# A change to a kernel

A Trainium2 kernel in raw Bass. Each change is traced through the code before it is run; then its result is given, and at the end why.

## The inputs

From the reference program:

~~~python
D_MODEL = 1024
BATCH = 1
SEQ = 256
DEPTH = 2
CHUNK = 64
N_A_LAYERS = DEPTH // 2
N_B_LAYERS = DEPTH - N_A_LAYERS
EPS = 1e-6
MA_HEADS = 8
MA_QK = 64
MA_V = D_MODEL // MA_HEADS
MA_CONV = 4
MA_QK_COLS = 2 * MA_HEADS * MA_QK
MA_PROJ = MA_QK_COLS + 2 * D_MODEL + 2 * MA_HEADS
SB_HEADS = 16
SB_DIM = D_MODEL // SB_HEADS
SB_BLOCK = 128
PEER_HEADS = 8
PEER_NKEYS = 128
PEER_EXPERTS = PEER_NKEYS * PEER_NKEYS
PEER_QDIM = 256
PEER_TOPK = 16
PEER_BLOCK = 128
PLE_DIM = 256
N_MIXERS = 2
D_FF = 2816
FFN_HALF = 0.5
MLA_HEADS = 16
MLA_Q_RANK = 512
MLA_KV_RANK = 256
MLA_NOPE = 64
MLA_ROPE = 32
MLA_V = 64
ROPE_THETA = 10000.0
FOX_HEADS = 16
FOX_HEAD_DIM = 64
Q_BLOCK = 128
N_MLA_LAYERS = (DEPTH + N_MIXERS - 1) // N_MIXERS
N_FOX_LAYERS = DEPTH // N_MIXERS
_drawn_inputs = setup_inputs
def setup_inputs(seed=0):
    out = dict(first_inputs(seed))
    for name, value in second_inputs(seed + 1).items():
        if name != "x":
            out[name + "_2"] = value
    return out
def setup_inputs(seed=0):
    import zlib
    import numpy as np
    out = dict(_drawn_inputs(seed))
    spreads = {}
    factors = {'ada_b': 3.315,
     'norm_mix_g': 6.409,
     'norm_ffn_g': 4.495,
     'ma_hnorm_g': 7.991,
     'kv_ada_b': 8.0,
     'kv_norm_g': 8.0,
     'k_norm_g': 8.0,
     'sb_q_norm_g': 8.0,
     'mla_g_q_lat_2': 3.612,
     'mla_g_qn_2': 3.76,
     'mla_g_kn_2': 3.477,
     'fox_g_qn_2': 3.949,
     'fox_g_kn_2': 3.056,
     'g_ple_2': 5.648}
    for name, (base, spread) in spreads.items():
        noise = np.random.default_rng([zlib.crc32(name.encode()), seed]).standard_normal(out[name].shape)
        drawn = base * np.exp(spread * noise) if base else spread * noise
        out[name] = __import__('jax').numpy.asarray(drawn.astype(out[name].dtype))
    for name, factor in factors.items():
        out[name] = (out[name] * factor).astype(out[name].dtype)
    return out
~~~

## The kernel

This version passes the check below. Parts that the changes do not touch are left out, as marked.

~~~python
import math
from contextlib import ExitStack
import numpy as np
import concourse.bass as bass
from concourse import mybir
F32 = mybir.dt.float32
F32R = mybir.dt.float32r
I32 = mybir.dt.int32
U32 = mybir.dt.uint32
ALU = mybir.AluOpType
ACT = mybir.ActivationFunctionType
AX = mybir.AxisListType
P = 128
S = 256
NT = S // P
D = 1024
KD = D // P
TW = 512
# ... lines 19 to 21 left out
MH, MQK, MV = 8, 64, 128
SH, SD = 16, 64
# ... lines 24 to 40 left out
def build(nc, d):
    ctx = ExitStack()
    with ctx:
# ... lines 44 to 60 left out
        WHF = nc.alloc_sbuf_tensor_at("sb_w_hi_whole", [P, RING * UNIT], F32, offset=wh_at)
# ... lines 62 to 67 left out
        own_column = sb("own_column", [P, 32, 32])
        ident = sb("ident", [P, P])
        ones = sb("ones", [P, P])
        after = sb("after", [P, P])
# ... lines 72 to 77 left out
        ccol = sb("ccol", [P, KD])
        ss = sb("ss", [P, 64])
# ... lines 80 to 87 left out
        gain_cols = sb("gain_cols", [P, 108])
# ... lines 89 to 94 left out
        ARENA = 18432
        arena_at = nc.sbuf_base
        A = sb("arena", [P, ARENA])
        AR = nc.alloc_sbuf_tensor_at("sb_arena_r", [P, ARENA], F32R, offset=arena_at)
        PS = ctx.enter_context(nc.psum_tensor("ps", [P, 8, TW], F32))
        def part(start, *shape, of=None):
            n = int(np.prod(shape))
            assert start + n <= ARENA, (start, shape)
            v = (A if of is None else of)[:, start:start + n]
            if len(shape) == 2:
                v = v.rearrange("p (a b) -> p a b", b=shape[1])
            elif len(shape) == 3:
                v = v.rearrange("p (a b c) -> p a b c", b=shape[1], c=shape[2])
            elif len(shape) == 4:
                v = v.rearrange("p (a b c e) -> p a b c e", b=shape[1], c=shape[2], e=shape[3])
            return v
# ... lines 111 to 121 stand in the diff
                return MOD[:, at_:at_ + TW], c % 12 in (2, 3, 8, 9)
            return KVMOD[:, (c - 24) * TW:(c - 23) * TW], c >= 26
        STAGES = []
        def stage(kind, **kw):
            kw["kind"] = kind
            kw["n"] = len(STAGES)
            STAGES.append(kw)
        gains = []
        def norm(src, width, gain, shift=None, scale=None, dst=None, ada=()):
            gains.append((gain, width))
            stage("norm", ada=ada, src=src, width=width, gain=len(gains) - 1, shift=shift, scale=scale,
                  dst=dst or (lambda t: H[:, t, 0:width]))
        def turn(jobs):
            stage("turn", jobs=jobs)
        def linear(name, kc, tiles, width, out, fetch=None, root=None, soft=False, x=XT, of=None):
            stage("linear", weights=name, kc=kc, tiles=tiles, width=width, out=out, fetch=fetch, root=root, soft=soft,
# ... lines 138 to 140 left out
        def headnorm(heads, hd, *sides, times=None, ada=()):
            stage("headnorm", heads=heads, hd=hd, sides=sides, gain=len(gains), times=times, ada=ada)
            gains.extend((gain, heads * hd if times is not None else hd) for _, gain, _ in sides)
        column_gains = []
# ... lines 145 to 149 left out
        def model_prep(gain, soft=True, row=False):
            prep((lambda t: X[:, t, :], KD, gain, 0, 0), soft=soft, row=row)
        def model_norm(gain, shift=None, scale=None, ada=()):
            norm(lambda t: X[:, t, :], D, gain, shift, scale, ada=ada)
# ... lines 154 to 160 left out
        def ffn(name, gain, soft=True):
            model_prep(gain, soft=soft, row=True)
            stage("ffn", weights=name, soft=True)
        model_norm("norm_mix_g0", mod(0), mod(1), ada=(2, 3, 0, 1))
        m_qk, m_conv = part(0, 8, S), part(2048, 8, S)
        m_v = part(4096, NT, MH, MV + 1)
        m_o = part(6160, NT, D)
        m_h = part(8208, NT, D)
        stage("linearT", weights="ma_w_qk", tiles=2, dst=m_qk, soft=True)
        stage("mixer_in", soft=True, ada=(4, 5, 6, 7), sources=[("ma_w_g", n) for n in range(2)] +
# ... lines 171 to 182 stand in the diff
        stage("weave", loads=loads * NT, gain=len(gains), soft=True)
        gains.append(("norm_ffn_g1", D))
        def embed(i):
            model_prep(f"g_ple{i}")
            e_g, e_p = part(0, NT, D), part(2048, NT, 256)
            e_pT = part(2560, 2, S, of=AR), part(3072, 2, S, of=AR)
            linear(f"ple_gate{i}", KD, 2, TW, lambda t, j: ("sigmoid", e_g[:, t, j * TW:(j + 1) * TW]),
                   fetch=(f"p{i}", e_p, e_pT, i + 1), root=0, soft=True)
            linear(f"ple_proj{i}", 2, 2, TW,
                   lambda t, j: ("residual", X[:, t, j * TW:(j + 1) * TW], e_g[:, t, j * TW:(j + 1) * TW]),
                   soft=True, x=e_pT, of=STAGES[-1])
# ... lines 194 to 201 left out
        linear("mla_w_in", KD, 2, 400, copy_to(a_z, 400), root=0, soft=True)
# ... lines 203 to 237 left out
        back_loaded = [sem("back_loaded0"), sem("back_loaded1")]
# ... lines 239 to 259 left out
        SEM = {n: sem(n) for n in names}
# ... lines 261 to 326 left out
        for st in STAGES:
# ... lines 328 to 331 left out
            st["units"] = {"linear": st.get("tiles", 0) * st.get("kc", 0) // 2,
                           "linearT": st.get("tiles", 0) * KD // 2, "mixer_in": 18, "queries": 16,
                           "ffn": 3 * FB, "mla_in": 14, "fox_in": 25}.get(st["kind"], 0)
# ... lines 335 to 339 left out
        for st, after_ in zip(STAGES, STAGES[1:] + [{}]):
# ... lines 341 to 343 left out
        for n, st in enumerate(STAGES):
# ... lines 345 to 369 left out
        for st in STAGES[1:]:
            groups.append(groups[-1] + (not st.get("soft")))
        def at(st, name, n=0):
# ... lines 373 to 409 left out
        def picking(t, score, cand, hot, rest, h0=0, heads=PH):
            at_ = [0]
# ... lines 412 to 469 left out
        w_gains = WHF[:, 4096:4224]
# ... lines 471 to 524 left out
        gains_loaded = sem("gains_loaded")
        f_diag = part(17408, NT, P)
        def used(pos, turn=0):
            return RING + pos + 1 + turn * RING
        def split_hi(act, st, q, turn=0):
# ... lines 530 to 537 left out
        def upper_part(act, st, q, turn=0):
# ... lines 539 to 542 left out
        def split_lo(dve, st, q, turn=0):
# ... lines 544 to 546 left out
        def lower_part(eng, e, st, q, turn=0):
# ... lines 548 to 553 left out
        def _(sp):
# ... lines 555 to 567 left out
            for st in STAGES:
                units, pos = st["units"], st["unit0"]
                if st["kind"] == "queries":
                    sp.dma_start(A[:, 15488:15488 + 2 * PK], d["sub_keys0"][0]).then_inc(keys_loaded, 16)
# ... lines 572 to 599 left out
        def _(pool):
# ... lines 601 to 618 left out
            pool.affine_select(out=ident[:, :], in_=ident[:, :], compare_op=ALU.not_equal, fill=1.0,
# ... lines 620 to 622 left out
            pool.affine_select(out=after[:, :], in_=ones[:, :], compare_op=ALU.is_gt, fill=0.0,
# ... lines 624 to 626 left out
            pool.affine_select(out=upto[:, :], in_=ones[:, :], compare_op=ALU.is_ge, fill=0.0,
                               base=0, pattern=[[1, P]], channel_multiplier=-1)
            pool.affine_select(out=causal[:, :], in_=causal[:, :], compare_op=ALU.is_ge, fill=-MASKED,
                               base=P, pattern=[[-1, S]], channel_multiplier=1)
            pool.drain().then_inc(consts_ready, 1)
            def own_columns():
                pool.memset(own_column[:, :, :], 0.0)
                pool.drain()
# ... lines 635 to 663 stand in the diff
                    pool.sem_inc(SEM["claimed"], 1)
                for r in range(8 * PSLOTS):
                    w, n = r // PSLOTS, r % PSLOTS
                    layer, t, kind = window(w)
                    if r == 0:
# ... lines 669 to 676 left out
                    if r == 12:
                        claim("gains_turned", 1)
                    if r == 2 * PSLOTS:
                        claim("row_spread", len(KEPT))
# ... lines 681 to 700 left out
            def queries(st):
# ... lines 702 to 715 left out
            for st in STAGES:
                if st["kind"] == "weave":
                    weave(st)
                elif st["kind"] == "mla_in":
                    mla_in(st)
                elif st["kind"] == "fox_in":
                    fox_in(st)
                elif st["kind"] == "queries":
                    queries(st)
                elif st.get("next"):
                    for q in range(st["next"]["split_before"]):
                        lower_part(pool, nc.gpsimd, st["next"], q)
# ... lines 728 to 736 stand in the diff
            hidden(0, 0)
            with eng.Fori(0, (FB - 2) // 2) as i:
                for b in range(2):
                    for q in range(3):
# ... lines 741 to 745 left out
        def _(pe):
            mm, tr = nc.tensor.matmul, nc.tensor.transpose
# ... lines 748 to 750 left out
            def keep_warm(products, bank=7):
                for _ in range(products):
                    mm(PS[:, bank, :], warm[:, 0:P], warm[:, :], start=True, stop=True)
# ... lines 754 to 828 left out
            def products(st, n):
                pairs = spare_banks(st)
                bank = pairs[n % len(pairs)][0]
                if n >= len(pairs):
                    pe.wait_ge(SEM["parts_ready"], at(st, "parts_ready", n - len(pairs) + 1))
                for u in range(KD // 2):
                    product(st, n, u, bank)
            def product(st, n, u, bank):
# ... lines 837 to 839 left out
                for k in range(2):
                    kk = 2 * u + k
# ... lines 842 to 845 left out
            def whole(st, n):
                pairs = spare_banks(st)
                if n >= len(pairs):
                    pe.wait_ge(SEM["whole_taken"], at(st, "whole_taken", n - len(pairs) + 1))
                pe.wait_ge(SEM["parts_ready"], at(st, "parts_ready", n + 1))
                k, c = SUMS + CHUNKS, st["ada"][n]
                mm(PS[:, pairs[n % len(pairs)][1], :], groups_sum[0:k, c:c + 1].to_broadcast([k, P]), PARTIAL[0:k, n % 2, :],
                   start=True, stop=True).then_inc(SEM["whole_ready"], 1)
# ... lines 854 to 1038 left out
            def headnorm(st):
                modulations(st)
            def turn(st):
                transposes(st, st["jobs"])
            def norm(st):
# ... lines 1044 to 1049 left out
                if not st["ada"]:
                    keep_warm(4)
            def mlstm(st):
                q_of = lambda h: m_conv[(h % 2) * MQK:(h % 2 + 1) * MQK, h // 2, :]
                k_of = lambda h: m_conv[(h % 2) * MQK:(h % 2 + 1) * MQK, MH // 2 + h // 2, :]
                def scores(h):
# ... lines 1056 to 1058 left out
                    mm(PS[:, b, 0:S], ident[0:MH, h:h + 1].to_broadcast([MH, P]), g_m[0:MH, :],
                       start=True, stop=True).then_inc(SEM["decay_spread"], 1)
                    mm(PS[:, 2 + b, 0:S], k_of(h)[:, 0:P], q_of(h), start=True, stop=True)
                    mm(PS[:, 2 + b, S:S + P], k_of(h)[:, P:S], q_of(h)[:, P:S], start=True, stop=True
                       ).then_inc(SEM["scores_ready"], 1)
                scores(0)
                for h in range(MH):
                    if h + 1 < MH:
                        scores(h + 1)
                    if 0 < h <= len(st["ada"]):
                        whole(st, h - 1)
                    if h < len(st["ada"]):
                        products(st, h)
                    b = h % 2
                    pe.wait_ge(SEM["probs_ready"], at(st, "probs_ready", h + 1))
                    if h >= 2:
                        pe.wait_ge(SEM["pv_taken"], at(st, "pv_taken", h - 1))
                    mm(PS[:, 4 + b, 0:MV + 1], m_p[:, b, 0:P], m_v[:, 0, h, :], start=True, stop=True)
                    mm(PS[:, 4 + b, 256:256 + MV + 1], m_p[:, b, P:S], m_v[:, 0, h, :], start=True, stop=False)
                    mm(PS[:, 4 + b, 256:256 + MV + 1], m_p[:, b, S:S + P], m_v[:, 1, h, :], start=False, stop=True
                       ).then_inc(SEM["pv_ready"], 1)
            def queries(st):
                def bank_clear(n):
                    if 8 <= n < 12:
                        pe.wait_ge(SEM["turned_taken1"], at(st, "turned_taken1", n - 5))
                    elif 12 <= n < 14:
                        pe.wait_ge(SEM[f"score_out{n - 12}"], at(st, f"score_out{n - 12}", 1))
                    elif n >= 14:
                        pe.wait_ge(SEM["turned_taken0"], at(st, "turned_taken0", n - 5))
                def key_products(t, b0, bank):
                    for b in range(b0, b0 + 8):
                        for n, (a, c) in enumerate(PASSES):
                            ins = mm(PS[:, bank + (b - b0) // 4, (b % 4) * P:(b % 4 + 1) * P],
# ... lines 1092 to 1096 left out
                for q in range(16):
                    j, u = divmod(q, 4)
                    w = [x.rearrange("p (k n) -> p k n", n=TW) for x in unit_of(st, q)]
                    for b in range(4):
# ... lines 1101 to 1109 left out
                        elif u == 3:
# ... lines 1111 to 1117 left out
                products(st, 0)
# ... lines 1119 to 1121 left out
                for n in range(1, len(st["ada"])):
                    products(st, n)
                    whole(st, n - 1)
                whole(st, len(st["ada"]) - 1)
            def weave(st):
                def gather(w, k):
                    layer, t, kind = window(w)
# ... lines 1129 to 1141 stand in the diff
                            mm(PS[:, 3, :], ident[:, 32 * r:32 * r + 1].to_broadcast([P, P]), KEPT_ROWS[:, :], start=True, stop=True
                               ).then_inc(SEM["row_spread"], 1)
                    if kind == 0:
                        if k == 8:
                            pe.wait_ge(SEM["picked"], at(st, "picked", (0, 1, 3, 5)[w // 2]))
                            tr(PS[:, 2, 0:P], EXPERTF[:, t, :], ident[:, :]).then_inc(SEM["list_turned"], 1)
                        return
                    if k == 0:
                        pe.wait_ge(SEM["weights_ready"], w // 2 + 1)
                        tr(PS[:, 2, P:2 * P], WEIGHTS[:, t, :], ident[:, :]).then_inc(SEM["weights_turned"], 1)
# ... lines 1152 to 1157 left out
                    for c in range(2):
                        for g in range(TICK):
                            ins = mm(PS[32 * g:32 * g + 32, c, :], WIDE[:, k, g, :],
# ... lines 1161 to 1164 left out
                def chain(t):
                    turns, cols, units = 14 * t, 12 * t, st["unit0"] + len(st["loads"]) // NT * t
# ... lines 1167 to 1176 left out
                    def column(x=w_xT):
                        nonlocal cols, units
                        pe.wait_ge(SEM["tile_taken"], turns)
                        if cols >= 3:
                            pe.wait_ge(SEM["col_taken"], cols - 2)
                        for u in range(4):
                            pe.wait_ge(w_loaded[units % RING], (units // RING + 1) * 16)
# ... lines 1184 to 1189 left out
                    def scores(g):
# ... lines 1191 to 1197 left out
                        for b in range(t, -1, -1):
                            for pair in range(HG // 2):
                                for odd in range(2):
                                    rows, at_ = slice(odd * SD, odd * SD + SD), (pair * (t + 1) + b) * P
# ... lines 1202 to 1279 left out
                    pe.wait_ge(w_loaded[units % RING], (units // RING + 1) * 16)
# ... lines 1281 to 1405 left out
        def _(act):
# ... lines 1407 to 1412 left out
            act.dma_start(ccol[:, :], d["c"]).then_inc(cond_loaded, 16)
# ... lines 1414 to 1419 left out
            f(ccol[:, :], ccol[:, :], ACT.Silu).then_inc(SEM["cond_ready"], 1)
            act.dma_start(bias8[0:MH, :], d["ma_b_if"]).then_inc(inputs_loaded, 16)
# ... lines 1422 to 1434 left out
            def prep(st):
# ... lines 1436 to 1439 left out
                for p in st["parts"]:
                    for c in range(p["chunks"]):
                        act.wait_ge(SEM["chunk_turned"], at(st, "chunk_turned", n + 1))
                        f(XT[0][:, p["xt"] + c, :], PS[:, st["bank0"] + n % 4, n // 4 * S:(n // 4 + 1) * S], ACT.Copy,
                          scale=gain_cols[:, p["gain"] + c:p["gain"] + c + 1]).then_inc(SEM["chunk_hi"], 1)
# ... lines 1445 to 1454 left out
            def roots_spread(st, bank):
                if st["row_of"]:
                    act.wait_ge(SEM["rs_spread"], at(st["row_of"], "rs_spread", 1))
                    f(rs_row[:, :], PS[:, bank, 0:S], ACT.Copy).then_inc(SEM["row_ready"], 1)
# ... lines 1459 to 1510 left out
            def log_sigmoid_in(m, pre, a, e):
# ... lines 1512 to 1515 left out
                f(e[0:m, :], e[0:m, :], ACT.Ln, bias=1.0).then_inc(SEM["log_out"], 1)
# ... lines 1517 to 1554 left out
            def taken(st, jobs):
                n = 0
                for _, chunks, width, dst in jobs:
                    for t in range(NT):
                        for c0 in range(0, chunks, 4):
                            if n % 2 == 0 or isinstance(dst, tuple):
                                c1 = min(c0 + 4, chunks)
                                act.wait_ge(SEM["turned"], at(st, "turned", n + 1))
                                f((dst[0] if isinstance(dst, tuple) else dst)[0:width, c0:c1, t * P:(t + 1) * P],
                                  PS[0:width, n % 8, 0:(c1 - c0) * P].rearrange("p (a b) -> p a b", b=P),
                                  ACT.Copy).then_inc(SEM["turned_taken0"], 1)
# ... lines 1566 to 1573 left out
            def norm(st):
# ... lines 1575 to 1580 left out
                for t in range(NT):
                    f(st["dst"](t), st["src"](t), ACT.Square, accum_out=ss[:, t:t + 1])
                    act.drain()
                    f(rms[:, t:t + 1], ss[:, t:t + 1], ACT.Sqrt, scale=1.0 / w, bias=eps[:, 0:1]
# ... lines 1585 to 1588 left out
            def headnorm(st):
                if st["gain"] + 1 < len(gains):
                    load_gain(st["gain"] + 1)
                n, m = st["heads"] * st["hd"], NT * st["heads"]
                src = st["sides"][0][0]
                for t in range(NT):
                    f(H[:, t, 0:n], heads_of(src, t, n), ACT.Square).then_inc(SEM["sq_ready"], 1)
                act.wait_ge(SEM["sum_ready"], at(st, "sum_ready", NT))
                f(rms[:, 0:m], ss[:, 0:m], ACT.Sqrt, scale=1.0 / st["hd"], bias=eps[:, 0:1]).then_inc(SEM["rms_ready"], 1)
                modulations(st)
            def mlstm(st):
                act.wait_ge(SEM["rowsT_ready"], at(st, "rowsT_ready"))
                f(m_floor, PS[:, 5, 0:NT * MH].rearrange("p (a b) -> p a b", b=MH), ACT.Exp
                  ).then_inc(SEM["floor_ready"], 1)
                for h in range(MH):
                    act.wait_ge(SEM["exponent_ready"], at(st, "exponent_ready", h + 1))
                    f(m_w[:, h % 2, :], m_w[:, h % 2, :], ACT.Exp).then_inc(SEM["exp_ready"], 1)
                    if h < len(st["ada"]):
                        part_of(st, h)
                    if 0 < h <= len(st["ada"]):
                        modulated(st, h - 1)
            def tile_in_psum(t):
                for c in range(2):
                    ins = f(PS[:, c, :], H[:, t, c * TW:(c + 1) * TW], ACT.Copy)
                ins.then_inc(SEM["h_in_psum"], 1)
            def gains_in():
                row = 0
                for name, n in column_gains:
                    act.dma_start(w_gains[row:row + n, :], d[name].rearrange("(k p) -> k p", p=P)
                                  ).then_inc(gains_loaded, 16)
                    row += n
                for name in ("k_norm_g", "sb_q_norm_g"):
                    for c in range(2):
                        act.dma_start(w_gains[row:row + 1, c * SD:(c + 1) * SD], d[name].unsqueeze(0)
                                      ).then_inc(gains_loaded, 16)
                    row += 1
                for name, n in WOVEN_GAINS:
                    act.dma_start(w_gains[row:row + n, :], d[name].rearrange("(k p) -> k p", p=P)
                                  ).then_inc(gains_loaded, 16)
                    row += n
# ... lines 1629 to 1635 stand in the diff
            def queries(st):
                def query_taken(n):
                    if n % 4 == 3:
                        act.wait_ge(unit_used, used(st["unit0"] + n))
                    else:
                        act.wait_ge(SEM["bank_ready"], at(st, "bank_ready", n // 4 * 3 + n % 4 + 1))
                    src = PS[:, QUERY_BANK[n], 0:S]
                    if n >= 8:
                        f(QUERY_RAW[:, n, :], src, ACT.Copy)
                    f(QUERY[0][:, n, :], src, ACT.Copy).then_inc(SEM["turned_taken0"], 1)
                def scores_taken(half, bank, b):
                    act.wait_ge(SEM["scored"], at(st, "scored", 2 * half + bank % 2 + 1))
                    return f(SCORE[:, b:b + 4, :], PS[:, bank, :].rearrange("p (a b) -> p a b", b=P), ACT.Copy)
# ... lines 1649 to 1655 left out
                f(KEYS[0], KEYS_RAW, ACT.Copy).then_inc(SEM["sub_hi"], 1)
# ... lines 1657 to 1681 left out
            def part_of(st, n):
                act.wait_ge(unit_used, used(chunk_at(st, n, 3)))
                if n >= 2:
                    act.wait_ge(SEM["whole_ready"], at(st, "whole_ready", n - 1))
                pairs = spare_banks(st)
                f(PARTIAL[0:SUMS, n % 2, :], PS[0:SUMS, pairs[n % len(pairs)][0], :], ACT.Copy).then_inc(SEM["parts_ready"], 1)
            def modulated(st, n):
                pairs = spare_banks(st)
                c = st["ada"][n]
                dst, is_scale = modulation(c)
                rows = slice(0, P)
                if c in KEPT:
                    rows = slice(32 * KEPT.index(c), 32 * KEPT.index(c) + 1)
                    dst = KEPT_ROWS[rows, :]
                act.wait_ge(SEM["whole_ready"], at(st, "whole_ready", n + 1))
                f(dst, PS[rows, pairs[n % len(pairs)][1], :], ACT.Copy, bias=1.0 if is_scale else 0.0
                  ).then_inc(SEM["whole_taken"], 1)
            def modulations(st, first=0, end=None):
                end = len(st["ada"]) if end is None else end
                for n in range(first, end):
                    part_of(st, n)
                    if n > first:
                        modulated(st, n - 1)
                if end > first:
                    modulated(st, end - 1)
            def weave(st):
# ... lines 1708 to 1710 left out
                def gather(w, k):
                    layer, t, kind = window(w)
                    if w == 0 and k == 4:
                        act.wait_ge(SEM["gains_turned"], 1)
                        f(gain_cols[:, 0:70], PS[:, 3, 0:70], ACT.Copy)
# ... lines 1716 to 1729 stand in the diff
                            act.wait_ge(SEM["row_spread"], r + 1)
                            f(modulation(c)[0], PS[:, 3, :], ACT.Copy).then_inc(SEM["row_moved"], 1)
                    if kind == 0 and k == 0 and w:
                        if w == 4:
                            act.wait_ge(SEM["normed"], 2)
                        elif w == 6:
# ... lines 1736 to 1743 left out
                def chain(t):
                    turns, cols, units = 14 * t, 12 * t, st["unit0"] + len(st["loads"]) // NT * t
                    def stats(n):
                        act.wait_ge(SEM["x_ready"], 2 * t + n + 1)
                        f(H[:, t, :], X[:, t, :], ACT.Square, accum_out=ss[:, ROOT:ROOT + 1])
# ... lines 1749 to 1751 left out
                    def taken(dst, jobs=2, gain=1.0):
                        nonlocal turns
                        for b in range(jobs):
                            act.wait_ge(SEM["tile_turned"], turns + 1)
                            f(dst[:, 4 * b:4 * b + 4, :], PS[:, 3 + turns % 2, :].rearrange("p (a b) -> p a b", b=P),
                              ACT.Copy, scale=gain).then_inc(SEM["tile_taken"], 1)
                            turns += 1
                    def moved_in(dst, which, b, turn_):
                        for c in range(4):
                            scale, shift = moved(4 * b + c)[which]
                            ins = f(dst[:, 4 * b + c, :], PS[:, 3 + turn_ % 2, c * P:(c + 1) * P], ACT.Identity,
                                    scale=scale, bias=shift)
                        return ins
                    def column(dst):
                        nonlocal cols, units
                        units += 4
                        act.wait_ge(unit_used, used(units - 1))
                        if dst is not None:
                            f(dst, PS[:, 5 + cols % 3, :], ACT.Copy).then_inc(SEM["col_taken"], 1)
                        cols += 1
                    def soft(g):
# ... lines 1773 to 1778 left out
                        f(x, x, ACT.Ln, bias=1.0).then_inc(SEM["soft_ready"], 1)
# ... lines 1780 to 1814 left out
                    for g in range(4):
# ... lines 1816 to 1822 left out
                        f(H[:, t, g * 256:(g + 1) * 256], PS[:, 7, 0:256], ACT.Copy).then_inc(SEM["values_taken"], 1)
# ... lines 1824 to 1843 left out
                    for b in range(4):
                        if b == 3:
                            act.wait_ge(unit_used, used(units))
# ... lines 1847 to 1856 left out
            def block_taken(st, n, t, dst, root):
# ... lines 1858 to 1862 left out
                f(dst, src, ACT.Copy, scale=tok_rs[:, 2 * root + t:2 * root + t + 1]).then_inc(SEM[f"bank_free{t}"], 1)
            def heads_taken(st, first, dst, width, gain, groups=8):
                for n in range(first, first + groups, 2):
                    act.wait_ge(SEM["turned"], at(st, "turned", n + 1))
                    t, h0 = n % 8 // 4, n % 4 * 4
                    f(dst[0:width, h0:h0 + 4, t * P:(t + 1) * P],
                      PS[0:width, n % 4, :].rearrange("p (a b) -> p a b", b=P), ACT.Copy,
                      scale=gain_cols[0:width, gain:gain + 1]).then_inc(SEM["turned_taken0"], 1)
# ... lines 1871 to 1875 left out
            def mla_in(st):
# ... lines 1877 to 1896 left out
                for t in range(NT):
                    ins = f(rms[:, t * AH:(t + 1) * AH], ss[:, t * AH:(t + 1) * AH], ACT.Sqrt, scale=1.0 / MLA_D,
                            bias=pe_bias[:, t:t + 1])
# ... lines 1900 to 1916 left out
                f(rms[:, 32:64], ss[:, 32:64], ACT.Sqrt, bias=eps_of[:, 0:1]).then_inc(SEM["rms_ready"], 1)
                load_table(ACT.Exp)
                exps(STAGES[st["n"] + 1], 0)
            def fox_in(st):
# ... lines 1921 to 1934 left out
                f(rms[:, 0:32], ss[:, 0:32], ACT.Sqrt, scale=1.0 / FOX_D, bias=eps[:, 0:1]).then_inc(SEM["rms_ready"], 1)
# ... lines 1936 to 1946 left out
                f(f_q[:, :, :, FOX_D:FOX_D + 1], ss[:, 32:64].rearrange("p (t h o) -> p t h o", t=NT, o=1), ACT.Sqrt,
                  bias=eps_of[:, 1:2]).then_inc(SEM["rms_ready"], 1)
# ... lines 1949 to 1989 left out
            def ffn(st):
                def hidden(fb, i):
# ... lines 1992 to 1994 left out
                    if fb == FB - 1:
                        act.wait_ge(unit_used, used(st["unit0"] + 3 * fb - 1))
                        f(f_low[:, b, 0, :], PS[:, 2 * b, S:2 * S], ACT.Copy).then_inc(SEM["hidden_low"], 1)
                    else:
                        act.wait_ge(unit_used, used(st["unit0"] + (1 if fb == 0 else 3 * fb), i))
                        f(f_low[:, b], PS[:, 2 * b:2 * b + 2, S:2 * S], ACT.Copy).then_inc(SEM["hidden_low"], 1)
                    act.wait_ge(SEM["hidden_gate"], at(st, "hidden_gate", fb + 1) + 2 * i)
                    f(f_gate[:, b, :], f_gate[:, b, :], ACT.Silu).then_inc(SEM["hidden_silu"], 1)
                    if fb == FB - 1:
                        act.wait_ge(unit_used, used(st["unit0"] + 3 * fb))
                        f(f_low[:, b, 1, :], PS[:, 2 * b + 1, S:2 * S], ACT.Copy).then_inc(SEM["hidden_low"], 1)
                    act.wait_ge(SEM["hidden_raw"], at(st, "hidden_raw", fb + 1) + 2 * i)
                    f(f_hidden[0][:, b, :], f_raw[:, b, :], ACT.Copy).then_inc(SEM["hidden_hi"], 1)
                ffn_schedule(act, lambda q, i: split_hi(act, st, q, i), hidden)
                ahead(st)
            parts = dict(prep=prep, norm=norm, linear=linear, linearT=linearT, mixer_in=mixer_in, mlstm=mlstm,
                         headnorm=headnorm, turn=turn, queries=queries,
# ... lines 2012 to 2022 left out
        def _(dve):
# ... lines 2024 to 2082 left out
            def linear(st):
# ... lines 2084 to 2087 left out
                for j in range(st["tiles"]):
# ... lines 2089 to 2092 left out
                    for t in range(NT):
                        what, dst, *gate = st["out"](t, j)
                        if what == "residual" or (what == "copy" and t == 1):
# ... lines 2096 to 2108 left out
                            elif gate[0] is None:
                                tt(dst, dst, src, ALU.add).then_inc(SEM["x_added"], 1)
                            else:
# ... lines 2112 to 2115 left out
                                tt(dst, dst, tmp, ALU.add).then_inc(SEM["x_added"], 1)
# ... lines 2117 to 2151 left out
            def mixer_in(st):
# ... lines 2153 to 2171 left out
                for q in range(1, 16):
# ... lines 2173 to 2179 left out
                    if q == 14:
                        dve.wait_ge(SEM["rowsT_ready"], at(st, "rowsT_ready", 1))
                        cp(m_rT, PS[:, 4, 0:NT * MH].rearrange("p (a b) -> p a b", b=MH)).then_inc(SEM["rows_taken"], 1)
# ... lines 2183 to 2202 left out
            def norm(st):
# ... lines 2204 to 2222 left out
                for c in range(0 if st["n"] else 2):
                    dve.wait_ge(SEM["whole_taken"], at(st, "whole_taken", 3 + c))
                    cols = slice(c * TW, (c + 1) * TW)
# ... lines 2226 to 2232 left out
            def headnorm(st):
                heads, hd, times = st["heads"], st["hd"], st["times"]
                n, m, src = heads * hd, NT * heads, st["sides"][0][0]
                for t in range(NT):
                    dve.wait_ge(SEM["sq_ready"], at(st, "sq_ready", t + 1))
                    v.tensor_reduce(out=ss[:, t * heads:(t + 1) * heads],
                                    in_=H[:, t, 0:n].rearrange("p (h e) -> p h e", e=hd), axis=AX.X, op=ALU.add
                                    ).then_inc(SEM["sum_ready"], 1)
                r = rs[:, 0:m]
                dve.wait_ge(SEM["rms_ready"], at(st, "rms_ready", 1))
                v.reciprocal(r, rms[:, 0:m])
                dve.drain()
                for t in range(NT):
                    x = heads_of(src, t, n).rearrange("p (h e) -> p h e", e=hd)
                    tt(x, x, r[:, t * heads:(t + 1) * heads].unsqueeze(2).to_broadcast([P, heads, hd]), ALU.mult)
                dve.drain()
                gain_wait(st)
                for t in range(NT):
                    x = heads_of(src, t, n)
                    tt(x, x, GAIN[:, st["gain"] % 2, 0:n], ALU.mult)
                dve.drain()
                for t in range(NT):
                    x = heads_of(src, t, n)
                    tt(x, x, times[:, t, :], ALU.mult)
            def mlstm(st):
                def exponent(h):
                    b = h % 2
                    dve.wait_ge(SEM["decay_spread"], at(st, "decay_spread", h + 1))
                    for s in range(2):
                        cols = slice(0, S) if s == 0 else slice(S, S + P)
# ... lines 2263 to 2362 left out
            def queries(st):
# ... lines 2364 to 2377 left out
                dve.wait_ge(SEM["back_ready"], len(BACKGROUND))
# ... lines 2379 to 2385 left out
            def weave(st):
# ... lines 2387 to 2423 left out
                def last_mix_in():
                    dve.wait_ge(SEM["mix_free"], 4 * PSLOTS)
                    for c in range(2):
                        cols = slice(c * TW, (c + 1) * TW)
                        tt(H[:, 1, cols], PS[:, c, :], mod(5)[:, cols], ALU.mult)
                        dve.drain()
                        tt(X[:, 1, cols], X[:, 1, cols], H[:, 1, cols], ALU.add).then_inc(SEM["x_ready"], 1)
                def mix_in(t, layer):
# ... lines 2432 to 2435 left out
                    tt(X[:, t, :], X[:, t, :], H[:, t, :], ALU.add).then_inc(SEM["x_ready"], 1)
                def chain(t):
# ... lines 2438 to 2443 left out
                    def norm(shift, scale):
# ... lines 2445 to 2452 left out
                        tt(h, h, shift, ALU.add).then_inc(SEM["normed"], 1)
# ... lines 2454 to 2502 left out
                    for j in range(2):
                        dve.wait_ge(unit_used, used(st["unit0"] + len(st["loads"]) // NT * t + 24 + 4 * j + 3))
                        cols = slice(j * TW, (j + 1) * TW)
# ... lines 2506 to 2582 left out
            def mla_in(st):
# ... lines 2584 to 2594 left out
                for t in range(NT):
                    sums(st, t + 1, H[:, t, :], ss[:, t * AH:(t + 1) * AH], NOPE).then_inc(SEM["sum_ready"], 1)
# ... lines 2597 to 2619 left out
            def fox_in(st):
# ... lines 2621 to 2629 left out
                for t in range(NT):
                    sums(st, t + 1, H[:, t, :], ss[:, t * AH:(t + 1) * AH], FOX_D).then_inc(SEM["sum_ready"], 1)
# ... lines 2632 to 2641 left out
                for t in range(NT):
                    sums(st, 3 + t, H[:, t, :], ss[:, 32 + t * AH:48 + t * AH], FOX_D).then_inc(SEM["sum_ready"], 1)
# ... lines 2644 to 2710 left out
            def ffn(st):
# ... lines 2712 to 2738 left out
                for c in range(2):
# ... lines 2740 to 2743 left out
                    for t in range(NT):
                        x = X[:, t, c * TW:(c + 1) * TW]
                        stt(x, PS[:, 4 + 2 * t + c, :], 0.5, x, ALU.mult, ALU.add).then_inc(SEM["x_added"], 1)
            parts = dict(prep=prep, norm=norm, linear=linear, linearT=linearT, mixer_in=mixer_in, mlstm=mlstm,
                         headnorm=headnorm, turn=lambda st: taken(st, st["jobs"]), queries=queries,
# ... lines 2749 to 2839 left out
~~~

## The check

Each version is built for the chip and then run in the instruction-level simulator with its race detector on. The run must end, and the outputs must be finite and agree with the reference within bounds. A version can fail by a data race, a semaphore race, a deadlock, NaN or inf, wrong values, a read of memory that it has not written, or a refusal by the build. The simulator fills memory that was never written with NaN and refuses most reads of bytes that still belong to an earlier tile.

## Change 1, to the kernel above

~~~diff
--- before.py
+++ after.py
@@ -111,11 +111,10 @@
         PARTIAL = part(14464, 2, TW)
         CHUNKS = 28
         SUMS = 97
-        BACKGROUND = (24, 25, 26, 27, 12, 13, 14, 15)
-        EARLY_CHUNKS = 6
-        KEPT = (18, 19, 20, 21)
-        BACK_SLOT = [part(16384 + 1024 * n, 2, TW) for n in range(2)]
-        BACK_TMP = own_column[:, :, :].rearrange("p a b -> p (a b)")
+        BACKGROUND = (24, 25, 26, 27)
+        KEPT = (18, 19)
+        BACK_SLOT = [A[:, 16384 + 1024 * n:17408 + 1024 * n] for n in range(2)]
+        BACK_SUM = own_column[:, :, :].rearrange("p a b -> p (a b)")
         def modulation(c):
             if c < 24:
                 at_ = c % 12 * TW
@@ -171,12 +170,12 @@
               [("ma_w_vo", n) for n in range(16)])
         STAGES[-2]["ahead"] = STAGES[-1]
         STAGES[-1]["split_before"] = 2
-        stage("mlstm", ada=(8, 9, 10, 11, 18, 19))
-        headnorm(MH, MV, (m_h, "ma_hnorm_g", 1.0), times=m_o, ada=(20, 21))
+        stage("mlstm", ada=(8, 9, 10, 11, 12, 13, 14, 15))
+        headnorm(MH, MV, (m_h, "ma_hnorm_g", 1.0), times=m_o, ada=(18, 19))
         turn([(lambda t, k: m_h[:, t, k * P:(k + 1) * P], KD, P, XT)])
         linear("ma_w_out", KD, 2, TW, residual(mod(2)), soft=True)
         model_norm("norm_ffn_g0", mod(3), mod(4), ada=(16, 17))
-        stage("queries", weights="peer_w_q0", ada=(22, 23), soft=True)
+        stage("queries", weights="peer_w_q0", ada=(20, 21, 22, 23), soft=True)
         loads = [("kv_w", n, UNIT) for n in range(16)] + [("sb_w_q", n, UNIT) for n in range(8)] + \
                 [("sb_w_out", n, UNIT) for n in range(8)] + [("peer_w_q1", n, UNIT) for n in range(16)] + \
                 [("sub_keys1", 0, 2 * PK)]
@@ -635,29 +634,28 @@
                 pool.affine_select(out=own_column[:, :, :], in_=own_column[:, :, :], compare_op=ALU.not_equal, fill=1.0,
                                    base=0, pattern=[[1, 32], [-1, 32]], channel_multiplier=0)
                 pool.drain().then_inc(consts_ready, 1)
-            def background(first, end):
+            def background():
+                units = 4 * len(BACKGROUND)
                 def load(n):
-                    c, u = BACKGROUND[n // 4], n % 4
-                    pool.dma_start(BACK_SLOT[n % 2], d["ada_w1"][4 * (c - 12) + u].rearrange("p (k n) -> p k n", n=TW)
-                                   ).then_inc(back_loaded[n % 2], 16)
-                for n in range(4 * first, 4 * first + 2):
+                    pool.dma_start(BACK_SLOT[n % 2], d["ada_w1"][4 * (BACKGROUND[0] - 12) + n]).then_inc(back_loaded[n % 2], 16)
+                for n in range(2):
                     load(n)
-                for n in range(4 * first, 4 * end):
-                    total = modulation(BACKGROUND[n // 4])[0]
+                for n in range(units):
+                    u, slot = n % 4, BACK_SLOT[n % 2]
                     pool.wait_ge(back_loaded[n % 2], 16 * (n // 2 + 1))
-                    for k in range(2):
-                        kk = n % 4 * 2 + k
-                        pool.tensor_scalar(BACK_TMP[:, k * TW:(k + 1) * TW] if kk else total, BACK_SLOT[n % 2][:, k, :],
-                                           ccol[:, kk:kk + 1], None, ALU.mult)
+                    by_row = lambda x: x.rearrange("p (k n) -> p k n", n=TW)
+                    pool.tensor_tensor(by_row(slot if u else BACK_SUM), by_row(slot),
+                                       ccol[:, 2 * u:2 * u + 2].unsqueeze(2).to_broadcast([P, 2, TW]), ALU.mult)
                     pool.drain()
-                    if n + 2 < 4 * end:
+                    if u:
+                        pool.tensor_tensor(BACK_SUM, BACK_SUM, slot, ALU.add)
+                        pool.drain()
+                    if n + 2 < units:
                         load(n + 2)
-                    for k in range(2):
-                        if n % 4 + k:
-                            pool.tensor_tensor(total, total, BACK_TMP[:, k * TW:(k + 1) * TW], ALU.add)
-                            pool.drain()
-                    if n % 4 == 3:
-                        pool.sem_inc(SEM["back_ready"], 1)
+                    if u == 3:
+                        pool.tensor_tensor(modulation(BACKGROUND[n // 4])[0], BACK_SUM[:, 0:TW], BACK_SUM[:, TW:2 * TW],
+                                           ALU.add)
+                        pool.drain().then_inc(SEM["back_ready"], 1)
             def weave(st):
                 def claim(name, count):
                     pool.wait_ge(SEM[name], count)
@@ -728,9 +726,7 @@
                 if st["n"] == 0:
                     pool.wait_ge(SEM["h_ready"], at(st, "h_ready", NT))
                     pool.wait_ge(SEM["cond_ready"], 1)
-                    background(0, EARLY_CHUNKS)
-                elif st["kind"] == "turn":
-                    background(EARLY_CHUNKS, len(BACKGROUND))
+                    background()
         def ffn_schedule(eng, unit, hidden):
             for q in range(5):
                 unit(q, 0)
@@ -1129,13 +1125,16 @@
                     if w == 0 and k == 4:
                         pe.wait_ge(SEM["whole_taken"], at(st, "whole_taken"))
                         pe.wait_ge(SEM["back_ready"], len(BACKGROUND))
-                        pe.wait_ge(gains_loaded, 16 * (len(column_gains) + 14))
+                        pe.wait_ge(gains_loaded, 16 * (len(column_gains) + 12))
                         for n, x in enumerate((mod(1), KVMOD[:, D:2 * D], mod(0), KVMOD[:, 0:D])):
                             for k_ in range(KD):
-                                mm(PS[:, 3, 128 + KD * n + k_:129 + KD * n + k_], x[:, k_ * P:(k_ + 1) * P], ones[:, 0:1],
-                                   start=True, stop=True)
+                                column, cols = PS[:, 3, 128 + KD * n + k_:129 + KD * n + k_], slice(k_ * P, (k_ + 1) * P)
+                                if n % 2:
+                                    mm(column, x[:, cols], ones[:, 0:1], start=True, stop=True)
+                                else:
+                                    tr(column, x[0:1, cols], ident[0:1, 0:1])
                         tr(PS[0:64, 3, 160:164], w_head_gains[0:4, :], ident[0:4, 0:4])
-                        tr(PS[:, 3, 0:120], w_gains[0:120, :], ident[0:120, 0:120]).then_inc(SEM["gains_turned"], 1)
+                        tr(PS[:, 3, 0:104], w_gains[0:104, :], ident[0:104, 0:104]).then_inc(SEM["gains_turned"], 1)
                     if w == 0 and k == 5:
                         for r in range(len(KEPT)):
                             pe.wait_ge(SEM["row_moved"], r + 1)
@@ -1629,7 +1628,7 @@
                 row_of_bias = row
                 for row, name in enumerate(("fox_g_qn", "fox_g_kn", "mla_g_qn", "mla_g_kn")):
                     act.dma_start(w_head_gains[row:row + 1, :], d[name][0:64].unsqueeze(0)).then_inc(gains_loaded, 16)
-                for name, first in (("ada_b1", D), ("kv_ada_b", D), ("ada_b1", 0), ("kv_ada_b", 0)):
+                for name, first in (("kv_ada_b", D), ("kv_ada_b", 0)):
                     act.dma_start(w_gains[row_of_bias:row_of_bias + KD, :],
                                   d[name][first:first + D].rearrange("(k p) -> k p", p=P)).then_inc(gains_loaded, 16)
                     row_of_bias += KD
@@ -1716,14 +1715,18 @@
                         f(gain_cols[0:64, 70:74], PS[0:64, 3, 160:164], ACT.Copy)
                         f(gain_cols[:, 74:76], PS[:, 3, 70:72], ACT.Copy)
                         f(ss[:, 0:16], PS[:, 3, 72:88], ACT.Copy)
-                        f(ss[:, 16:32], PS[:, 3, 88:104], ACT.Copy, bias=1.0)
-                        f(ss[:, 32:48], PS[:, 3, 104:120], ACT.Copy)
+                        f(ss[:, 16:24], PS[:, 3, 88:96], ACT.Copy, bias=1.0)
+                        f(ss[:, 24:32], PS[:, 3, 96:104], ACT.Copy)
+                        f(gain_cols[:, 92:100], PS[:, 3, 144:152], ACT.Copy)
                         act.drain()
-                        for n in range(4 * KD):
-                            f(gain_cols[:, 76 + n:77 + n], PS[:, 3, 128 + n:129 + n], ACT.Identity, bias=ss[:, 16 + n:17 + n])
+                        for n in range(KD):
+                            f(gain_cols[:, 76 + n:77 + n], PS[:, 3, 128 + n:129 + n], ACT.Copy, scale=ss[:, n:n + 1])
+                            for m in range(2):
+                                at_, own = 84 + 16 * m + n, 16 + KD * m + n
+                                f(gain_cols[:, at_:at_ + 1], PS[:, 3, 52 + at_:53 + at_], ACT.Identity, bias=ss[:, own:own + 1])
                         act.drain().then_inc(SEM["row_moved"], 1)
-                        for n in range(2 * KD):
-                            f(gain_cols[:, 76 + n:77 + n], gain_cols[:, 76 + n:77 + n], ACT.Copy, scale=ss[:, n:n + 1])
+                        for n in range(KD):
+                            f(gain_cols[:, 84 + n:85 + n], gain_cols[:, 84 + n:85 + n], ACT.Copy, scale=ss[:, KD + n:KD + n + 1])
                         act.drain()
                     if w == 0 and k == 5:
                         for r, c in enumerate(KEPT):
~~~

### Trace

1. Hunks, in order.
 - Layout: `BACKGROUND` shrinks from 8 chunks to (24..27), `KEPT` to (18, 19). `EARLY_CHUNKS` goes, `BACK_SLOT` becomes flat [P, 1024] and `BACK_TMP` becomes `BACK_SUM`.
 - Stages: `mlstm` gets eight ada chunks (8..15) instead of six, `headnorm` gets (18, 19), `queries` gets (20..23).
 - Pool `background`: one pass over 16 units, two slots, semaphores `back_loaded0/1` and `back_ready`.
 - Pool driver: one call at stage 0, none at `turn`.
 - PE weave: gains count 14 to 12, transposes for mod(1)/mod(0), `w_gains` rows 120 to 104.
 - ACT `gains_in`: four bias names become two.
 - ACT weave: new column arithmetic on `gain_cols`, `ss` and PSUM bank 3.

2. Slots. `A[:, 16384 + 1024 * n:17408 + 1024 * n]` gives 16384:17408 and 17408:18432, which end at ARENA = 18432. These are the bytes that `part(16384 + 1024 * n, 2, TW)` gave, since 2*512 = 1024. `BACK_SUM` is 32*32 = 1024 wide, equal to the [P, 1024] operand. Name check: the printed uses of `EARLY_CHUNKS` and `BACK_TMP` are all removed. The space is unchanged.

3. Background by hand. n = 0, u = 0: wait `back_loaded0` >= 16; `BACK_SUM` = slot0 * ccol[:, 0:2] broadcast; drain; load(2) into slot 0. n = 1: wait `back_loaded1` >= 16; slot1 is multiplied in place by ccol[:, 2:4]; drain; `BACK_SUM` += slot1; drain; load(3). n = 3: the sum is formed, load(5) starts, then the two halves are added into modulation(24)[0] and the drain increments `back_ready`.
 Could load(n + 2) overwrite a slot still being read? The `pool.drain()` before it closes that for both branches of u. n = 15: u = 3, no load, `back_ready` reaches 4, and the waits use `len(BACKGROUND)` = 4. One load is outstanding per semaphore, so the wait 16*(n//2+1) has one meaning.
 The DRAM index is 4*(24-12)+n = 48..63, the same units as before for chunks 24..27. Operands are all SBUF, legal for GpSimd. At n = 4, `BACK_SUM` is rewritten after the drain of n = 3. This closes.

4. Who now produces chunks 12..15? The `mlstm` stage, through `products`, `part_of`, `whole` and `modulated`. PE runs `for h in range(MH)` with MH = 8 and `if 0 < h <= len(st["ada"]): whole(st, h - 1)`, then `if h < len(st["ada"]): products(st, h)`.
 Old trips, len 6: products at h = 0..5, whole(0) at h = 1 up to whole(5) at h = 6. Six of each.
 New trips, len 8: h = 0 gives products(0). h = 1 gives whole(0), products(1). h = 4 gives whole(3), products(4). h = 7 gives whole(6), products(7). whole(7) would need h = 8, which `range(MH)` does not reach.
 Does anything after the loop issue it? The PE body ends with the `pv_ready` matmul and the next printed line is `def queries(st):`, with no omission marked between. `queries` by contrast closes with its own `whole(st, len(st["ada"]) - 1)`.

5. The same question for ACT. `if h < len(st["ada"]): part_of(st, h)` runs for 0..7; `if 0 < h <= len(st["ada"]): modulated(st, h - 1)` runs for 0..6. The next printed line is `def tile_in_psum(t)`. So modulated(7) is absent too. The stage gives eight `parts_ready` but seven `whole_ready` and seven `whole_taken`. Chunk 15, slot 15 % 12 = 3, columns 1536:2048 of MOD, keeps chunk 3 of the earlier layer.

6. What do the counters do with the missing increment? `at(st, name, n)` is a stage base plus n; its table is in lines left out. In `modulated` every stage waits `at(st, "whole_ready", n + 1)`, and the generic user `modulations` makes one of each per entry of `st["ada"]`, so the natural count for a stage is len(ada). On that reading the base after `mlstm`, call it B, counts eight from `mlstm`, while the real value is B - 1.
 The case that the table counts what was really issued would give finite but stale scale columns instead. The passing code's six were equal under both readings, so they do not decide.

7. Follow the first reading into `headnorm`, ada (18, 19). PE: whole(0) raises `whole_ready` to B, whole(1) to B + 1, provided its own wait on `whole_taken` is not needed. If `spare_banks` has one pair, whole(1) waits for `whole_taken` at base + 1, while ACT waits for whole(1): an immediate cycle.
 With two or more pairs: ACT part_of(0), part_of(1), then modulated(0) waits B + 1, met by whole(1). Then modulated(1) waits B + 2. The next PE increments are in the `norm_ffn_g0` stage with ada (16, 17), after `turn` and `linear`.
 The `turn` job has dst XT, a tuple in the code, so `taken` on ACT moves every group: `if n % 2 == 0 or isinstance(dst, tuple)`. ACT is stuck in `modulations` before it, so XT is never written and the `linear` products cannot have their operand. PE therefore does not reach the next `whole`, and ACT does not move. A cycle.

8. Even if some schedule got past that, weave has `pe.wait_ge(SEM["whole_taken"], at(st, "whole_taken"))`, the total over earlier stages, and it would be one short.

9. Could a data race come first? `whole_ready` is incremented by PE alone and the late wait makes ACT read later, not earlier. PE transposes into a bank whose whole sum ACT has not taken could conflict, if the omitted lines of `transposes` have no wait on `whole_taken`; those lines are not printed. PARTIAL slot 1 of the missing whole(7) is simply overwritten by a later part, with no reader in flight.

10. Remaining hunks. Gains: two DMAs fewer, 14 to 12; rows 2*8 = 16 fewer, 120 to 104. Both agree. PSUM columns: n = 0 at 128:136, 1 at 136:144, 2 at 144:152, 3 at 152:160. ACT reads 52+at_: m = 0 gives 136+n, m = 1 gives 152+n. Both are the KV columns, and 16+8m+n lies in ss 16:32. gain_cols 76..107 fits 108.
 `tr(column, x[0:1, cols], ident[0:1, 0:1])` takes one row of 128 to a [128, 1] column; fp32 writes one 4-byte word, and the Trainium skill's PSUM page describes the pairing only for narrower elements. That transposing leaves `first_mm` bits cleared is harmless, since nothing accumulates in that bank here. The two scale groups: 76+n uses ss[n], 84+n uses ss[8+n], matching the old order.

11. Weighing. The background rewrite and the column arithmetic hold. The fault is the eighth `mlstm` chunk: the one-step-delayed `whole`/`modulated` needs h = 8. Under len(ada) counts this stalls ACT in `headnorm`, PE behind it, on every schedule. Stale scales for layer 1 come second, if the omitted table counted otherwise; a bank race is a weaker third. The forecast is a hang.

Verdict before the run: it deadlocks (chance of passing: 4 in 100).

### Result

The version deadlocked.

~~~text
DeadlockException: Deadlock detected!
simulate(): machine quiescent with 40 timeline(s) still parked — deadlock:
  core 0 I-1161: parked on SemWait { wait: SyncWait { sync_type: semaphore, id: 121, ant_name: Some("hi_ready"), wait_mode: sem_ge_imm, wait_value: Some(27), wait_reg: None }, receive_overhead_ns: 35 }
  core 0 I-13369: parked on SemWait { wait: SyncWait { sync_type: semaphore, id: 197, ant_name: Some("whole_ready"), wait_mode: sem_ge_imm, wait_value: Some(18), wait_reg: None }, receive_overhead_ns: 8 }
  core 0 I-15205: parked on SemWait { wait: SyncWait { sync_type: semaphore, id: 100, ant_name: Some("stage_done"), wait_mode: sem_ge_imm, wait_value: Some(9), wait_reg: None }, receive_overhead_ns: 11 }
  core 0 I-261: parked on SemWait { wait: SyncWait { sync_type: semaphore, id: 120, ant_name: Some("unit_used"), wait_mode: sem_ge_imm, wait_value: Some(105), wait_reg: None }, receive_overhead_ns: 0 }
  core 0 I-7173: parked on SemWait { wait: SyncWait { sync_type: semaphore, id: 100, ant_name: Some("stage_done"), wait_mode: sem_ge_imm, wait_value: Some(9), wait_reg: None }, receive_overhead_ns: 29 }
[cut]
~~~

## Trying a fix

Steps 4 to 7 found this. `whole_ready` parked at 18 fits 4 + 4 + 8 + 2: `modulated(1)` in `headnorm`, based on eight sums from `mlstm`, which issues seven. The repair must issue `whole` and `modulated` for the eighth chunk after their loops.

~~~diff
--- before.py
+++ after.py
@@ -1074,4 +1074,5 @@
                     mm(PS[:, 4 + b, 256:256 + MV + 1], m_p[:, b, S:S + P], m_v[:, 1, h, :], start=False, stop=True
                        ).then_inc(SEM["pv_ready"], 1)
+                whole(st, MH - 1)
             def queries(st):
                 def bank_clear(n):
@@ -1607,4 +1608,5 @@
                     if 0 < h <= len(st["ada"]):
                         modulated(st, h - 1)
+                modulated(st, MH - 1)
             def tile_in_psum(t):
                 for c in range(2):
~~~

PE's last `whole` waits for the eighth `parts_ready`, which ACT gives before its last `modulated`, so neither call waits on the other in a circle, and `mlstm` counts eight of each. The late PSUM read could meet a later `whole` of `headnorm`; that stage is not soft, so a wait on `stage_done` likely separates them. The four chunks now in `queries`, whose ACT lines are left out, are the remaining risk. Chance of passing: 79 in 100.

The patched version passed the check.

The pass confirms that the missing last pair was the fault and that `queries` runs with four chunks; the `stage_done` separation stays a guess at left-out lines. The patched version was not run on a chip. The patch cures the fault and gives up no part of the change, but `MH - 1` ties both tails to exactly eight chunks. Printed `queries` and `modulations` already close with their last item. The other hunks passed together, so none is proven alone.

## Why change 1 failed

The rule comes from the code: each chunk of a stage's `ada` needs one `whole` on PE and one `modulated` on ACT, and a loop that issues them one trip late needs a trip more than it has chunks, or a last call of each after the loop. With six chunks the passing kernel had that trip inside `range(MH)`. A chip would hang too: the wait is unsatisfiable, a cause the Trainium skill's page on debugging hangs names.

The trace in hindsight. The forecast was right, by the real cause. Steps 4 and 5 decided it, running the trips on PE and on ACT, and step 7 predicted the wait at B + 2.

The result settles two open branches. Step 6 guessed at the left-out table; it does count eight for `mlstm`. Step 7's single-pair case would have parked at 17, so it did not occur. PE's later block rested partly on left-out lines.

Step 10 misstates the bits in "leaves `first_mm` bits cleared": they are `has_written` bits, and the PSUM page says an fp32 transpose did set them on its own outputs.

The other candidates, stale scales and a bank race, were conditional. The count of eight rules out the first. The patch does not order PE's later transposes after ACT's reads, but the patched version passed with the race detector on, so no such race was found there.

To carry over. When a list drained one trip late inside a fixed loop grows to the loop's trip count, run the last trip and look for the final drain after the loop, on both the producing and the consuming engine.
